# A change to a kernel

A Trainium2 kernel in Tile. Each change is traced through the code before it is run; then its result is given, and at the end why.

## The inputs

From the reference program:

~~~python
D_MODEL = 1024
BATCH = 1
SEQ = 512
DEPTH = 2
GRID_W = 64
CTX_LEN = 256
N_MIXERS = 2
N_HEADS = 16
HEAD_DIM = D_MODEL // N_HEADS
NA_KH = 8
NA_KW = 16
NA_QCB = NA_KW
NA_KCB = 2 * NA_KW
WA_KV_HEADS = 4
WA_GROUPS = N_HEADS // WA_KV_HEADS
WA_WINDOW = 128
WA_BLOCK = 128
D_FF = 2816
FFN_RES = 0.5
ROPE_BASE = 10000.0
N_MOD = 9
ALPHA = (2 * DEPTH) ** 0.25
BETA = (8 * DEPTH) ** -0.25
LN_EPS = 1e-5
NEG_INF = -1e30
N_NA_LAYERS = (DEPTH + 1) // 2
N_WA_LAYERS = DEPTH // 2
kernel_name = "hybrid_natten_swa_macaron_deepnorm"
_drawn_inputs = setup_inputs
def setup_inputs(seed: int = 0) -> dict:
    key = jax.random.key(seed)
    ks = jax.random.split(key, 16)
    f32 = jnp.float32
    dq = N_HEADS * HEAD_DIM
    dkv = WA_KV_HEADS * HEAD_DIM
    def nrm(k, shape, s):
        return jax.random.normal(k, shape, f32) * s
    return {
        "x": nrm(ks[0], (BATCH, SEQ, D_MODEL), 1.0),
        "c": nrm(ks[1], (BATCH, D_MODEL), 1.0),
        "ctx": nrm(ks[2], (BATCH, CTX_LEN, D_MODEL), 1.0),
        "c_ctx": nrm(ks[3], (D_MODEL,), 1.0),
        "w_mod": nrm(ks[4], (DEPTH, D_MODEL, N_MOD * D_MODEL), 0.5 * D_MODEL ** -0.5),
        "b_mod": nrm(ks[5], (DEPTH, N_MOD * D_MODEL), 0.02),
        "ln_g": 1.0 + nrm(ks[6], (DEPTH, 3, D_MODEL), 0.02),
        "ln_b": nrm(ks[7], (DEPTH, 3, D_MODEL), 0.02),
        "ffn_w_in": nrm(ks[8], (DEPTH, 2, D_MODEL, 2 * D_FF), D_MODEL ** -0.5),
        "ffn_w_out": nrm(ks[9], (DEPTH, 2, D_FF, D_MODEL), BETA * D_FF ** -0.5),
        "na_w_qkv": nrm(ks[10], (N_NA_LAYERS, D_MODEL, 3 * dq), D_MODEL ** -0.5),
        "na_w_o": nrm(ks[11], (N_NA_LAYERS, dq, D_MODEL), BETA * dq ** -0.5),
        "na_rpb": nrm(ks[12], (N_NA_LAYERS, N_HEADS, 2 * NA_KH - 1, 2 * NA_KW - 1), 0.1),
        "wa_w_qkv": nrm(ks[13], (N_WA_LAYERS, D_MODEL, dq + 2 * dkv), D_MODEL ** -0.5),
        "wa_w_o": nrm(ks[14], (N_WA_LAYERS, dq, D_MODEL), BETA * dq ** -0.5),
        "wa_sinks": nrm(ks[15], (N_WA_LAYERS, N_HEADS), 0.5),
    }
def setup_inputs(seed=0):
    import zlib
    import numpy as np
    out = dict(_drawn_inputs(seed))
    spreads = {}
    factors = {'ctx': 165.672, 'b_mod': 8.0, 'na_rpb': 58.878, 'wa_sinks': 178.929, 'c_ctx': 3.771}
    for name, (base, spread) in spreads.items():
        noise = np.random.default_rng([zlib.crc32(name.encode()), seed]).standard_normal(out[name].shape)
        drawn = base * np.exp(spread * noise) if base else spread * noise
        out[name] = __import__('jax').numpy.asarray(drawn.astype(out[name].dtype))
    for name, factor in factors.items():
        out[name] = (out[name] * factor).astype(out[name].dtype)
    return out
~~~

## The kernel

This version passes the check below. Parts that the changes do not touch are left out, as marked.

~~~python
import math
from contextlib import ExitStack
import concourse.bass as bass
import concourse.tile as tile
from concourse import mybir
from concourse._compat import with_exitstack
F32 = mybir.dt.float32
F32R = mybir.dt.float32r
BF16 = mybir.dt.bfloat16
I32 = mybir.dt.int32
AF = mybir.ActivationFunctionType
ALU = mybir.AluOpType
AX = mybir.AxisListType
PSUM = bass.MemoryType.PSUM
DRAM = bass.MemoryType.DRAM
P = 128
D = 1024
DT = D // P
NL = 512
NC = 256
NT = NL + NC
FF = 2816
NF = FF // P
NCH = NF // 2
EPS = 1e-5
ALPHA = 4.0 ** 0.25
BIG = 1e30
NH = 16
SLABS = 12
RW = 63
@with_exitstack
def hybrid_kernel(ctx: ExitStack, tc: tile.TileContext, h0, cc, crow, wmod, wmodt, bmod, lnp, wst,
                  rpbp, nmask, sinks, ropec, rmat, ident, wmask, out):
    nc = tc.nc
    cp = ctx.enter_context(tc.tile_pool(name="cp", bufs=1))
    rp = ctx.enter_context(tc.tile_pool(name="rp", bufs=1))
    wp = ctx.enter_context(tc.tile_pool(name="wp", bufs=1))
    tp = ctx.enter_context(tc.tile_pool(name="tp", bufs=1))
    pp = ctx.enter_context(tc.tile_pool(name="pp", bufs=1, space=PSUM))
    dp = ctx.enter_context(tc.tile_pool(name="dp", bufs=1, space=DRAM))
    banks = {"mm": 2, "s": 2, "c": 2, "t": 1, "o": 1}
    def bank(tag, nm):
        return pp.tile([P, 512], F32, tag=tag, name=nm, bufs=banks[tag])
    def t2(nm, tag="t2"):
        return tp.tile([P, 512], F32, tag=tag, name=nm, bufs={"t2": 6, "ln": 2, "sl": 2}[tag])
    c_sb = cp.tile([P, DT, 32], F32, name="c_sb")
    nc.sync.dma_start(c_sb[:], cc[:])
    idn = cp.tile([P, P], F32, name="idn")
    nc.scalar.dma_start(idn[:], ident[:])
    sel = cp.tile([P, 2], F32, name="sel")
    nc.vector.tensor_reduce(out=sel[:], in_=idn[:].rearrange("p (j s) -> p s j", j=4)[:, 0:2, :], axis=AX.X, op=ALU.add)
    bmod_sb = cp.tile([P, 2, 72], F32, name="bmod_sb")
    nc.scalar.dma_start(bmod_sb[:], bmod[:])
    lnp_sb = cp.tile([P, 2, 6, DT], F32, name="lnp_sb")
    nmask_sb = cp.tile([P, 3, 32], F32, name="nmask_sb")
    nsink = cp.tile([P, NH], F32, name="nsink")
    rm_sb = cp.tile([P, P], F32, name="rm_sb")
    onesd = cp.tile([P, P], F32, name="onesd")
    nc.vector.memset(onesd[:], 1.0 / D)
    zero = cp.tile([P, 4], F32, name="zero")
    nc.vector.memset(zero[:], 0.0)
    mod = [cp.tile([P, 72, 2], F32, name=f"mod{i}") for i in range(2)]
    nc.scalar.activation(c_sb[:], c_sb[:], AF.Silu)
    z = [rp.tile([P, NT], F32, name=f"z{d}") for d in range(DT)]
    zl = [t[:, 0:NL] for t in z]
    zspare = rp.tile([P, NL], F32, name="zspare")
    uh = [rp.tile([P, NT], F32R, name=f"uh{d}") for d in range(DT)]
    ul = [rp.tile([P, NT], F32R, name=f"ul{d}") for d in range(DT)]
    def zt(d, c0, c1):
        return zl[d][:, c0:c1] if c1 <= NL else z[d][:, c0:c1]
    wpos, loaded = [0], [None]
    def wunit(slabs=False, again=None):
        i = wpos[0] if again is None else again
        if again is None:
            wpos[0] += 1
        hs, ls = [], []
        for q in range(4):
            nm = f"{i}_{q}" + ("" if again is None else "b")
            raw = wp.tile([P, 512], F32, tag="wr", name=f"wr{nm}", bufs=3)
            loaded[0] = nc.sync.dma_start(raw[:], wst[i, :, q * 512:(q + 1) * 512])
            if slabs:
                hi, lo = [sp.tile([P, 512], F32R, tag="slab", name=f"w{x}{nm}", bufs=SLABS) for x in "hl"]
            else:
                hi, lo = [wp.tile([P, 512], F32R, tag=f"w{x}", name=f"w{x}{nm}", bufs=9) for x in "hl"]
            nc.scalar.copy(hi[:], raw[:])
            nc.gpsimd.tensor_tensor(out=lo[:], in0=raw[:], in1=hi[:].bitcast(F32), op=ALU.subtract)
            hs.append(hi)
            ls.append(lo)
        return hs, ls
    def kw(w, k, c0, c1):
        return [t[k // 2][:, k % 2 * 256 + c0:k % 2 * 256 + c1] for t in w]
    def rw(w, i, c0, c1):
        return [t[c0 // 256][:, i * 256 + c0 % 256:i * 256 + c0 % 256 + c1 - c0] for t in w]
    def mm3(ps, a, b, first, last):
        nc.tensor.matmul(ps, a[0], b[0], start=first, stop=False)
        nc.tensor.matmul(ps, a[0], b[1], start=False, stop=False)
        nc.tensor.matmul(ps, a[1], b[0], start=False, stop=last)
    def mmk(ps, w, m0, c0, c1):
        for k in range(DT):
            mm3(ps, kw(w, k, m0, m0 + P), [t[k][:, c0:c1] for t in (uh, ul)], k == 0, k == DT - 1)
    def gemv(layer, ch, pieces, tag):
        nm = f"{layer}_{ch}"
        ps = bank(tag, f"gm{nm}")
        kt = 0
        for t in pieces:
            for j in range(t.shape[1]):
                q = kt % 4
                nc.tensor.matmul(ps[32 * q:32 * q + 32, :], c_sb[:, kt, :], t[:, j, :], start=kt < 4, stop=kt >= 4,
                                 tile_position=(0, 32 * q))
                kt += 1
        ev = t2(f"gev{nm}")
        nc.scalar.copy(ev[:], ps[:])
        pt = bank(tag, f"gt{nm}")
        for j in range(4):
            nc.tensor.matmul(pt[:, 2 * j:2 * j + 2], ev[:, j * P:(j + 1) * P], sel[:], start=True, stop=True)
        for a in range(2):
            t = ch * 2 + 8 * a if ch < 4 else ch * 4 + 2 * a
            nc.vector.tensor_tensor(out=mod[layer][:, t:t + 2, :], in0=pt[:, 4 * a:4 * a + 4].rearrange("p (t s) -> p t s", s=2),
                                    in1=bmod_sb[:, layer, t:t + 2, None].broadcast_to([P, 2, 2]), op=ALU.add)
    def gemv_bg(layer, ch):
        pieces = []
        for q in range(8):
            t = sp.tile([P, 1, 512], F32, tag="slab", name=f"wm{layer}_{ch}_{q}", bufs=SLABS)
            nc.sync.dma_start(t[:], wmod[ch, q // 4, :, q % 4:q % 4 + 1, :])
            pieces.append(t)
        gemv(layer, ch, pieces, "o")
    bg, last, last_exp = [], [None], [None]
    def gemv_dve(layer, t0, t1):
        cb = []
        def start():
            for i in range(4):
                t = sp.tile([P, 512], F32, tag="slab", name=f"cb{layer}_{t0}_{i}", bufs=SLABS)
                nc.sync.dma_start(t[:], crow[i // 2, i % 2:i % 2 + 1, :].broadcast_to([P, 512]))
                behind(nc.scalar.activation(t[:], t[:], AF.Silu), last_exp[0])
                cb.append(t)
        def products(acc, t, half):
            w = sp.tile([P, 512], F32, tag="slab", name=f"wt{layer}_{t}_{half}", bufs=SLABS)
            nc.sync.dma_start(w[:], wmodt[layer, t, half])
            for st in range(2):
                for q in range(2):
                    junk = t2(f"jk{layer}_{t}_{half}_{st}_{q}", "ln")
                    x = nc.vector.tensor_tensor_reduce(out=junk[:, 0:256], in0=w[:, q * 256:q * 256 + 256],
                                                   in1=cb[2 * st + half][:, q * 256:q * 256 + 256], scale=1.0, scalar=0.0,
                                                   op0=ALU.mult, op1=ALU.add,
                                                   accum_out=acc[:, st, 2 * half + q:2 * half + q + 1])
                    behind(x, last[0])
                    yield
        def steps():
            start()
            for t in range(t0, t1):
                acc = tp.tile([P, 2, 4], F32, tag="gacc", name=f"ga{layer}_{t}", bufs=4)
                for half in range(2):
                    yield from products(acc, t, half)
                nc.vector.tensor_tensor(out=acc[:, :, 0:2], in0=acc[:, :, 0:2], in1=acc[:, :, 2:4], op=ALU.add)
                nc.vector.tensor_tensor(out=acc[:, :, 0:1], in0=acc[:, :, 0:1], in1=acc[:, :, 1:2], op=ALU.add)
                nc.vector.tensor_scalar(out=mod[layer][:, t, :], in0=acc[:, :, 0], scalar1=bmod_sb[:, layer, t:t + 1],
                                        scalar2=None, op0=ALU.add)
        bg.append((8 * (t1 - t0), steps()))
    def tick(n=1):
        for _ in range(n):
            if not bg:
                return
            if next(bg[0][1], "end") == "end":
                bg.pop(0)
    def mvec(layer, m):
        return mod[layer][:, m * 8:m * 8 + 8, :]
    def derive(layer, ln, mlayer, m, q=None):
        nm = f"{layer}_{ln}_{mlayer}_{m}_{q}"
        sl = slice(0, DT) if q is None else slice(q * 2, q * 2 + 2)
        n = sl.stop - sl.start
        sc = cp.tile([P, n, 2], F32, name=f"sc{nm}")
# ... lines 172 to 174 left out
        bi = cp.tile([P, n, 2], F32, name=f"bi{nm}")
# ... lines 176 to 180 left out
        ag = cp.tile([P, DT], F32, name=f"ag{nm}")
        ab = cp.tile([P, DT], F32, name=f"ab{nm}")
# ... lines 183 to 185 left out
    def gate(layer, m, w):
        gt = cp.tile([P, DT, 2], F32, name=f"gt{layer}_{m}")
        nc.vector.tensor_scalar(out=gt[:], in0=mvec(layer, m), scalar1=w, scalar2=None, op0=ALU.mult)
        return gt
    def rows(t):
        return t.rearrange("p (c r) -> p r c", r=8)
    def rowm(t):
        return t.rearrange("p (r c) -> p r c", c=64)
    def mod_out(nm, d, c0, c1, st, prm, rm=False, dd=None):
        sc, bi, ag, ab = prm
        dd = d if dd is None else dd
        n = c1 - c0
        zs = zt(d, c0, c1)
        s1, s2 = sc[:, dd, st:st + 1], bi[:, dd, st:st + 1]
        if nm == "in":
            uf = t2(f"uf{nm}_{d}", "ln" if d < 3 else "t2")
        elif nm == "l0_1":
            uf = gp.tile([P, 256], F32, tag="gs", name=f"uf{nm}_{d}", bufs=6)
        elif n <= 256:
            uf = sp.tile([P, 256], F32, tag="v", name=f"uf{nm}_{d}", bufs=9)
        else:
            uf = sp.tile([P, 512], F32, tag="slab", name=f"uf{nm}_{d}", bufs=SLABS)
        uo, uv, lo, zv = uh[d][:, c0:c1], uf[:, :n], ul[d][:, c0:c1], zs
        if rm:
            uo, uv, lo, zv = rowm(uo), rows(uv), rowm(lo), rows(zs)
        nc.scalar.activation(uf[:, :n], zs, AF.Identity, scale=s1, bias=s2)
        if d in (1, 2, 4, 5, 7):
            hi = nc.scalar.activation(uo, zv, AF.Identity, scale=s1, bias=s2)
        else:
            hi = nc.vector.tensor_scalar(out=uo, in0=zv, scalar1=s1, scalar2=s2, op0=ALU.mult, op1=ALU.add)
        return hi, nc.vector.tensor_tensor(out=lo, in0=uv, in1=uo.bitcast(F32), op=ALU.subtract)
    def keep(d, c0, c1, prm, rm=False):
        zs = zt(d, c0, c1)
        if rm:
            room = zspare[:] if d == 0 else z[d - 1][:, 0:NL]
            nc.gpsimd.tensor_scalar(out=rowm(room), in0=rows(zs), scalar1=prm[2][:, d:d + 1], scalar2=prm[3][:, d:d + 1],
                                    op0=ALU.mult, op1=ALU.add)
            zl[d] = room
        elif prm[2] is None:
            nc.gpsimd.tensor_scalar(out=zs, in0=zs, scalar1=ALPHA, scalar2=0.0, op0=ALU.mult, op1=ALU.add)
        else:
            nc.gpsimd.tensor_scalar(out=zs, in0=zs, scalar1=prm[2][:, d:d + 1], scalar2=prm[3][:, d:d + 1],
                                    op0=ALU.mult, op1=ALU.add)
    def behind(x, y):
        if y is not None and x.ins.engine == y.ins.engine:
            tc.add_manual_dep(x.ins, y.ins.name, mybir.DependencyInfo(
                mybir.DependencyClass.NoSync, mybir.DependencyReason.DATA), reason="order")
    def add(eng, out, a, b):
        eng.tensor_tensor(out=out, in0=a, in1=b, op=ALU.add)
    def rstd(nm, ve, n):
        y, t = [tp.tile([P, 4], F32, tag=x, name=f"{x}{nm}", bufs=2)[:, :n] for x in "yt"]
        nc.vector.tensor_scalar(out=y.bitcast(I32), in0=ve.bitcast(I32), scalar1=-0.5, scalar2=float(0x5F3759DF),
                                op0=ALU.mult, op1=ALU.add)
        for _ in range(3):
            nc.vector.scalar_tensor_tensor(out=t, in0=y, scalar=-0.5, in1=y, op0=ALU.mult, op1=ALU.mult)
            nc.vector.tensor_tensor(out=t, in0=t, in1=ve, op=ALU.mult)
            nc.vector.scalar_tensor_tensor(out=y, in0=t, scalar=1.5, in1=y, op0=ALU.add, op1=ALU.mult)
        return y
    def center(d, c0, c1, pm):
        zs = zt(d, c0, c1)
        nc.vector.tensor_tensor(out=zs, in0=zs, in1=pm, op=ALU.subtract)
        return zs
    def total(nm, n, src, split):
        accs = [t2(f"{nm}_{i}")[:, :n] for i in range(2)]
        for eng, acc, d0, d1 in ((nc.gpsimd, accs[0], 0, split), (nc.vector, accs[1], split, DT)):
            a = src(d0, acc)
            for d in range(d0 + 1, d1):
                if d == DT - 1:
                    add(eng, acc, a, accs[0])
                add(eng, acc, a, src(d, None))
                a = acc
        return accs[1]
    def mean(nm, c0, c1, tag):
        acc = total(f"as{nm}", c1 - c0, lambda d, acc: zt(d, c0, c1), 4)
        pm = bank(tag, f"pm{nm}")[:, :c1 - c0]
        nc.tensor.matmul(pm, onesd[:], acc, start=True, stop=True)
        return pm
    def spread(nm, y, n, tag):
        pr = bank(tag, f"pr{nm}")
        for j in range(n // P):
            x = nc.tensor.matmul(pr[:, j * P:(j + 1) * P], y[:, j:j + 1].broadcast_to([P, P]), idn[:], start=True, stop=True)
        return pr[:, :n], x
    def layer_norm_pe(nm, c0, c1, tags):
# ... lines 269 to 273 left out
        pv = bank(tags[1], f"pv{nm}")
# ... lines 275 to 282 left out
        ve = tp.tile([P, 4], F32, tag="ve", name=f"ve{nm}", bufs=2)[:, :nj]
        nc.vector.tensor_scalar(out=ve, in0=pv[:, :nj], scalar1=EPS, scalar2=None, op0=ALU.add)
        pr, _ = spread(nm, rstd(nm, ve, nj), n, tags[2])
        def norm(d):
            return nc.vector.tensor_tensor(out=zt(d, c0, c1), in0=zt(d, c0, c1), in1=pr, op=ALU.mult)
        return norm
    prev_ln, kept = [None], []
    def layer_norm(nm, c0, c1, tag):
        n = c1 - c0
        nj = n // P
        pm = mean(nm, c0, c1, tag)
        def square(d, acc):
            zs = center(d, c0, c1, pm)
            sq = acc if acc is not None else t2(f"sq{nm}_{d}", "ln")[:, :n]
            nc.scalar.activation(sq, zs, AF.Square)
            return sq
        acc = total(f"aq{nm}", n, square, 3)
        pv = bank(tag, f"pv{nm}")
# ... lines 301 to 303 left out
        ve = tp.tile([P, 4], F32, tag="ve", name=f"ve{nm}", bufs=2)[:, :nj]
        nc.vector.tensor_scalar(out=ve, in0=pv[:, :nj], scalar1=EPS, scalar2=None, op0=ALU.add)
        pr, prev_ln[0] = spread(nm, rstd(nm, ve, nj), n, tag)
        def norm(d):
            return nc.vector.tensor_tensor(out=zt(d, c0, c1), in0=zt(d, c0, c1), in1=pr, op=ALU.mult)
        return norm
    def ln_mod(nm, c0, c1, st, prm, rm, tag):
        norm = layer_norm(nm, c0, c1, tag)
        done = []
        for d in range(DT):
            x = norm(d)
            if d >= 2:
                behind(x, done[d - 2][0])
            if d >= 3:
                behind(x, done[d - 3][1])
            done.append(mod_out(nm, d, c0, c1, st, prm, rm))
        kept.append(lambda: [keep(d, c0, c1, prm, rm) for d in range(DT)])
    def flush():
        while kept:
            kept.pop(0)()
    def accumulate(pd, d, c0, c1, st, gt):
        last[0] = nc.vector.scalar_tensor_tensor(out=zt(d, c0, c1), in0=pd, scalar=gt[:, d, st:st + 1], in1=zt(d, c0, c1),
                                       op0=ALU.mult, op1=ALU.add)
    def ffn(nm, groups, gt, mid, post, units=(), opened={}, head=None, apart=None):
        units = list(units)
        head = head or groups
        def unit(slabs=False):
            return units.pop(0) if units else wunit(slabs)
        def av(w, f, g, gh, gl, ps=None):
            c0, c1, st = g
            n = c1 - c0
            if ps:
                pa, pv = ps
            else:
                pa = bank("mm", f"pa{nm}_{f}_{c0}")
                mmk(pa[:, :n], w, 0, c0, c1)
                pv = bank("c", f"pv{nm}_{f}_{c0}")
                mmk(pv[:, :n], w, P, c0, c1)
            sl = t2(f"sl{nm}_{f}_{c0}", "sl")
            nc.scalar.activation(sl[:, :n], pa[:, :n], AF.Silu)
            nc.vector.tensor_tensor(out=sl[:, :n], in0=pv[:, :n], in1=sl[:, :n], op=ALU.mult)
            nc.scalar.copy(gh[:, c0:c1], sl[:, :n])
            nc.vector.tensor_tensor(out=gl[:, c0:c1], in0=sl[:, :n], in1=gh[:, c0:c1].bitcast(F32), op=ALU.subtract)
        def down(w, ci, gs, g, ticks):
            c0, c1, st = g
            for d in range(DT):
                pd = bank("sst"[d % 3], f"pd{nm}_{ci}_{c0}_{d}")[:, :c1 - c0]
                for i in range(2):
                    mm3(pd, rw(w, i, d * P, (d + 1) * P), [t[:, c0:c1] for t in gs[i]], i == 0, i == 1)
                accumulate(pd, d, c0, c1, st, gts[0])
                if ticks:
                    tick(rate)
        gts = []
        if mid is not None:
            mid()
        gts.append(gt())
        rate = -(-sum(n for n, _ in bg) // (20 * (NCH - 3)))
        for ci in list(range(NCH)) + [("r", NCH - 2)]:
            r = isinstance(ci, tuple)
            i0 = wpos[0]
            late = ci == NCH - 2
            if late:
                again = i0
            w = [wunit(again=again + i) if r else unit(ci == NCH - 1 and i == 2) for i in range(3)]
            cn = f"r{ci[1]}" if r else f"{ci}"
            gs = [[gp.tile([P, NT], F32R, tag="gs", name=f"g{x}{nm}_{cn}_{i}", bufs=6) for x in "hl"] for i in range(2)]
            def avs(*todo):
                for g, i in todo:
                    if ci and ci != NCH - 1 and not r:
                        tick(rate)
                    av(w[i], f"{cn}_{i}", g, *gs[i], opened.get((i, g)) if ci == 0 else None)
            def dn(g):
                down(w[2], cn, gs, g, not r and 0 < ci < NCH - 1)
            if mid is not None and ci == 1:
                bias_tables()
            a, b = groups
            if r:
                avs((b, 0), (b, 1))
                dn(b)
                post(1)
            elif late:
                avs((a, 0), (a, 1))
                dn(a)
            elif ci == NCH - 1:
                avs((a, 0), (a, 1))
                dn(a)
# ... lines 390 to 392 left out
            elif ci == 0 and apart:
                apart()
                avs((head[0], 0), (head[0], 1))
                dn(head[0])
                w[0:2] = [wunit(again=i0 + i) for i in range(2)]
                avs(*[(g, i) for g in head[1:] for i in range(2)])
                for g in head[1:]:
                    dn(g)
            else:
                avs(*([(g, i) for g in head for i in range(2)] if ci == 0 else [(a, 0), (b, 0), (a, 1), (b, 1)]))
                dn(a)
                dn(b)
    def wo_pairs(nm, w, os, groups, gt, tags, base=0):
        for c0, c1, st in groups:
            for d in range(DT):
                pd = bank(tags[d % len(tags)], f"po{nm}_{c0}_{d}")[:, :c1 - c0]
                for i in range(2):
                    mm3(pd, rw(w, i, d * P, (d + 1) * P), [t[:, c0 - base:c1 - base] for t in os[i]], i == 0, i == 1)
                accumulate(pd, d, c0, c1, st, gt)
    evq, trq = [0], [0]
    def evac(out, in_):
        evq[0] += 1
        if evq[0] % 2:
            nc.scalar.copy(out, in_)
        else:
            nc.vector.tensor_copy(out, in_)
    def slab(nm):
        return sp.tile([P, NT], F32R, tag="slab", name=nm, bufs=SLABS)
    LOW, HIGH = slice(0, 64), slice(64, 128)
    def stack_q(q0, q1, c0, c1, src, scale):
        for q, hi, lo in ((q0, LOW, HIGH), (q1, HIGH, LOW)):
            nc.scalar.activation(q[hi, c0:c1], src[hi, :], AF.Copy, scale=scale)
            nc.vector.scalar_tensor_tensor(out=q[lo, c0:c1], in0=src[hi, :], scalar=scale, in1=q[hi, c0:c1].bitcast(F32),
                                           op0=ALU.mult, op1=ALU.subtract)
    def stack_k(k0, k1, kl0, kl1, c0, c1, src):
        for k, kl, own, other in ((k0, kl0, LOW, HIGH), (k1, kl1, HIGH, LOW)):
            nc.scalar.copy(k[own, c0:c1], src[own, :])
            nc.scalar.copy(k[other, c0:c1], src[own, :])
            nc.vector.tensor_tensor(out=kl[own, c0:c1], in0=src[own, :], in1=k[own, c0:c1].bitcast(F32), op=ALU.subtract)
            nc.scalar.copy(kl[other, c0:c1], kl[own, c0:c1].bitcast(F32))
    def scores(ps, q, k, kl, qc, kc):
        nc.tensor.matmul(ps, q[:, qc], k[:, kc], start=True, stop=False)
        nc.tensor.matmul(ps, q[:, qc], kl[:, kc], start=False, stop=True)
    def v_tiles(nm, w, js=range(NT // P), tags=("mm",)):
        res = []
        for j in js:
            ps = bank(tags[j % len(tags)], f"v{nm}_{j}")
            for k in range(DT):
                mm3(ps[:, :256], [t[k][:, j * P:(j + 1) * P] for t in (uh, ul)], kw(w, k, 0, 256), k == 0, k == DT - 1)
            vt = vtile(f"vt{nm}_{j}")
            evac(vt[:], ps[:, :256])
            res.append(vt)
        return res
    def vtile(nm):
        return sp.tile([P, 256], F32, tag="v", name=nm, bufs=9)
    def transpose(nm, p, order, tags):
        trq[0] += 1
        pt = bank(tags[trq[0] % len(tags)], f"tp{nm}")
        for j, s in enumerate(order):
            nc.tensor.transpose(pt[:, j * P:(j + 1) * P], p[:, s * P:(s + 1) * P], idn[:])
        n = len(order) * P
        evac(p[:, :n], pt[:, :n])
        return p
    def pv_mm(po, terms):
        for i, t in enumerate(terms):
            for h in range(2):
                nc.tensor.matmul(po[64 * h:64 * h + 64, :], t[h][0], t[h][1], start=i == 0, stop=i == len(terms) - 1)
    def split_o(oh, ol, po):
        nc.scalar.copy(oh, po)
        nc.vector.tensor_tensor(out=ol, in0=po, in1=oh.bitcast(F32), op=ALU.subtract)
    def scale_p(p, r):
        nc.gpsimd.tensor_scalar(out=p, in0=p, scalar1=r, scalar2=0.0, op0=ALU.mult, op1=ALU.add)
    def small(tag, nm):
        return tp.tile([P, 2], F32, tag=tag, name=nm, bufs=4)
    xd = dp.tile([NH, 8, RW, 8], F32, name="xd")
    yd = dp.tile([NH, 8, 16, RW * 8], F32, name="yd")
    def constants():
        for t, src in ((lnp_sb, lnp), (nmask_sb, nmask), (rm_sb, rmat)):
            behind(nc.sync.dma_start(t[:], src[:]), loaded[0])
        nc.sync.dma_start(nsink[:], sinks[:].broadcast_to([P, NH]))
        nc.vector.tensor_scalar(out=nsink[:], in0=nsink[:], scalar1=-1.0, scalar2=None, op0=ALU.mult)
    def bias_tables():
        for r in range(8):
            behind(nc.sync.dma_start(xd[:, r], rpbp[:, :, 7 - r:15 - r]), loaded[0])
        for h in range(NH):
            nc.sync.dma_start(yd[h], xd[h].rearrange("r c e -> r (c e)")[:, None, :].broadcast_to([8, 16, RW * 8]))
    KS = [0, 64, 192, 256]
    def na_mixer(gt, ctx_ln, post):
        def proj(qd):
            i0 = wpos[0]
            ws = [None, None]
            qk = [[slab(f"n{x}{qd}_{pr}") for x in ("q0", "q1", "k0", "k1", "l0", "l1")] for pr in range(2)]
            def half(pr, c0, c1, again=None):
                if ws[pr] is None or again is not None:
                    ws[pr] = wunit(again=again)
                sl = qk[pr]
                tag = "c" if qd == 0 and pr else "mm"
                ps = bank(tag, f"pq{qd}_{pr}_{c0}")[:, :c1 - c0]
                mmk(ps, ws[pr], 0, c0, c1)
                stack_q(*sl[0:2], c0, c1, ps, -0.125)
                ps = bank(tag, f"pk{qd}_{pr}_{c0}")[:, :c1 - c0]
                mmk(ps, ws[pr], P, c0, c1)
                stack_k(*sl[2:6], c0, c1, ps)
# ... lines 496 to 500 left out
                vt = v_tiles(f"n{qd}", wv, range(4), ("mm", "c"))
                half(0, NL, NT, i0)
                half(1, NL, NT, i0 + 1)
                vt += v_tiles(f"n{qd}", wv, range(4, 6), ("mm", "c"))
# ... lines 505 to 516 left out
        def vcols(t, pr, h):
            return t[:, pr * 128 + h * 64:pr * 128 + h * 64 + 64]
        def lat(qd, pr, st, oh, ol, cbs=range(4)):
# ... lines 520 to 522 left out
            for h in range(2):
                hh = qd * 4 + pr * 2 + h
                nb = gp.tile([P, 3, 256], F32, tag="gs", name=f"nb{hh}_{cbs[0]}", bufs=6)
# ... lines 526 to 583 left out
        def o_tiles(qd):
            return [[gp.tile([P, NT], F32R, tag="gs", name=f"o{x}{qd}_{pr}", bufs=6) for x in "hl"] for pr in range(2)]
        st = proj(0)
# ... lines 587 to 597 left out
        def wo2(i):
            wo_pairs(f"n2_{i}", w2, os, g3[i:i + 1], gt, ("c", "mm"))
        def wo3(i):
            wo_pairs(f"n3_{i}", w3, room[i], g3[i:i + 1], gt, ("c", "mm"), g3[i][0])
        def lat3(i, pr):
            lat(3, pr, st, *room[i][pr], range(2 * i, 2 * i + 2))
        def c3(pr):
            cself(3, pr, st, *room[2][pr])
# ... lines 606 to 618 left out
    mkb = cp.tile([P, 2, P], BF16, name="mkb")
    idb = cp.tile([P, P], BF16, name="idb")
    nc.vector.tensor_copy(idb[:], idn[:])
    def wa_mixer(gt, ctx_ln, post):
        rc = []
        for i in range(2):
            t = gp.tile([P, NL], F32, tag="gs", name=f"rc{i}", bufs=6)
# ... lines 626 to 629 left out
        nc.vector.tensor_copy(mkb[:].rearrange("p a b -> p (a b)"), mk[:, 0:256])
        def rope(nm, ps, scale):
            qe = t2(f"qe{nm}")
            nc.scalar.activation(qe[:], ps[:], AF.Copy, scale=scale)
            pr = bank("mm", f"pr{nm}")
            nc.tensor.matmul(pr[:], rm_sb[:], qe[:], start=True, stop=True)
            sn = t2(f"sn{nm}")
            nc.vector.tensor_tensor(out=sn[:], in0=pr[:], in1=rc[1][:], op=ALU.mult)
            nc.gpsimd.tensor_tensor(out=qe[:], in0=qe[:], in1=rc[0][:], op=ALU.mult)
            nc.vector.tensor_tensor(out=sn[:], in0=qe[:], in1=sn[:], op=ALU.add)
            return sn
# ... lines 641 to 649 left out
        def proj(u):
            w = wunit()
            qs = []
            for i in range(2):
                ps = bank("mm", f"wq{u}_{i}")
                mmk(ps[:], w, i * P, 0, NL)
                sl = [slab(f"wq{u}_{i}_{x}") for x in range(2)]
                stack_q(*sl, 0, NL, rope(f"q{u}_{i}", ps, -0.125), 1.0)
                qs.append(sl)
            return qs
# ... lines 660 to 670 left out
            def sink(h):
                return nsink[:, hd + 4 * h:hd + 4 * h + 1]
# ... lines 673 to 730 left out
                def vcols(t, h):
                    return t[:, (kp * 2 + h) * 64:(kp * 2 + h + 1) * 64]
# ... lines 733 to 737 left out
        def o_tiles(u):
            return [[gp.tile([P, NT], F32R, tag="gs", name=f"wo{x}{u}_{i}", bufs=6) for x in "hl"] for i in range(2)]
# ... lines 740 to 755 left out
    g3 = g1 + g2[1:]
    first, opened = [], []
    def open_av():
        for f in range(2):
            opened.append([(bank("mm", f"pa0a_{f}"), bank("c", f"pv0a_{f}"))] +
                          [(bank("s", "pa0a_b"), bank("s", "pv0a_b"))] * (f == 0))
    def step_av(q, f):
        for (c0, c1, _), ps in zip(g2, opened[f]):
            for i in range(2):
                for k in (2 * q, 2 * q + 1):
                    mm3(ps[i][:, :c1 - c0], kw(first[f], k, i * P, i * P + P), [t[k][:, c0:c1] for t in (uh, ul)],
                        k == 0, k == DT - 1)
    with tc.tile_pool(name="pre", bufs=1) as fp:
        open_av()
        for q in range(4):
            pieces = []
            for i in range(2):
                t = fp.tile([P, 4, 512], F32, tag="wm", name=f"wm0_{q}_{i}", bufs=7)
                nc.sync.dma_start(t[:], wmod[q, i])
                pieces.append(t)
            for d in (2 * q, 2 * q + 1):
                nc.sync.dma_start(z[d][:], h0[:, d, :])
            gemv(0, q, pieces, "ot"[q % 2])
            if q < 2:
# ... lines 780 to 791 left out
        step_av(3, 0)
        step_av(3, 1)
    gp = ctx.enter_context(tc.tile_pool(name="gp", bufs=1))
    sp = ctx.enter_context(tc.tile_pool(name="sp", bufs=1))
    cur = {}
    def lnpost(key, groups, layer, ln, mlayer, m, rm=False, tag="ooo"):
        def post(gi):
            if key not in cur:
                cur[key] = derive(layer, ln, mlayer, m)
            c0, c1, st = groups[gi]
            ln_mod(f"{key}_{gi}", c0, c1, st, cur[key], rm and c1 <= NL, tag[gi])
            if gi == len(groups) - 1:
                flush()
        return post
    def final(gi):
        c0, c1, st = g1[gi]
# ... lines 808 to 817 left out
    def late_gate():
        for ch in (4, 5):
            gemv_bg(0, ch)
        constants()
# ... lines 822 to 830 left out
    gemv_dve(1, 40, 72)
    post3 = lnpost("l3", g2, 1, 0, 1, 3, True)
    ffn("1a", g2, lambda: gate(1, 2, 0.5), None, lambda gi: post3(gi) if gi == 0 else None)
    post4 = lnpost("l4", g1, 1, 1, 1, 6, tag="to")
    wa_mixer(gate(1, 5, 1.0), lambda: post3(1), post4)
    ffn("1b", g1, lambda: gate(1, 8, 0.5), None, final,
        apart=lambda: post4(1))
def _tokens(a):
    return a.T.reshape(DT, P, -1).transpose(1, 0, 2)
def _k_unit(w):
    return w.reshape(DT, P, 256).transpose(1, 0, 2).reshape(P, 2048)
def _r_unit(w):
    return w.reshape(2, P, 4, 256).transpose(1, 2, 0, 3).reshape(P, 2048)
def _layout(np, x, c, ctx, c_ctx, w_mod, b_mod, ln_g, ln_b, ffn_w_in, ffn_w_out,
            na_w_qkv, na_w_o, na_rpb, wa_w_qkv, wa_w_o, wa_sinks):
    f = np.float32
    a = {}
    xg = x[0].reshape(8, 64, D).transpose(1, 0, 2).reshape(NL, D)
    a["h0"] = _tokens(np.concatenate([xg, ctx[0]], 0))
    cc = np.zeros((P, DT, 32), f)
    cc[:, :, 0] = c[0].reshape(DT, P).T
    cc[:, :, 1] = c_ctx.reshape(DT, P).T
    a["cc"] = cc
    a["crow"] = np.stack([c[0], c_ctx]).reshape(2, 2, 512)
    w = w_mod[0].reshape(2, 4, P, 9 * D)
    cols = [np.r_[q * 256:q * 256 + 256, D + q * 256:D + q * 256 + 256] for q in range(4)]
    a["wmod"] = np.stack([w[..., c] for c in cols + [np.r_[2 * D:2 * D + 512], np.r_[2 * D + 512:3 * D]]]).transpose(0, 1, 3, 2, 4)
    a["wmodt"] = w_mod.transpose(0, 2, 1).reshape(2, 72, P, 2, 512).transpose(0, 1, 3, 2, 4)
    a["bmod"] = b_mod.reshape(2, 72, P).transpose(2, 0, 1)
    a["lnp"] = np.stack([ln_g.reshape(6, DT, P), ln_b.reshape(6, DT, P)]).transpose(3, 0, 1, 2)
    units = []
    def ffn_units(i, j):
        for ci in range(NCH):
            for q in (2 * ci, 2 * ci + 1):
                units.append(_k_unit(np.concatenate([ffn_w_in[i, j][:, q * P:(q + 1) * P],
                                                     ffn_w_in[i, j][:, FF + q * P:FF + (q + 1) * P]], 1)))
            units.append(_r_unit(ffn_w_out[i, j][2 * ci * P:2 * (ci + 1) * P]))
    ffn_units(0, 0)
    wq = na_w_qkv[0]
    for qd in range(4):
        for pr in range(2):
            o = (qd * 2 + pr) * P
            units.append(_k_unit(np.concatenate([wq[:, o:o + P], wq[:, D + o:D + o + P]], 1)))
        units.append(_k_unit(wq[:, 2 * D + qd * 256:2 * D + (qd + 1) * 256]))
        if qd:
            units.append(_r_unit(na_w_o[0][(qd - 1) * 256:qd * 256]))
    units.append(_r_unit(na_w_o[0][768:1024]))
    ffn_units(0, 1)
# ... lines 879 to 897 left out
    for v, cb in enumerate((0, 1, 3)):
# ... lines 899 to 924 left out
_NAMES = ["h0", "cc", "crow", "wmod", "wmodt", "bmod", "lnp", "wst", "rpbp", "nmask", "sinks", "ropec", "rmat", "ident", "wmask"]
def kernel(**inputs):
# ... lines 927 to 934 left out
    for name in _NAMES:
        a = _np.ascontiguousarray(lay[name])
        arrays[f"in_{name}_dram"] = a
        args.append(nc.dram_tensor(f"in_{name}_dram", a.shape, _mybir.dt.from_np(a.dtype), kind="ExternalInput").ap())
    args.append(nc.dram_tensor("out_0_dram", (P, DT, NL), F32, kind="ExternalOutput").ap())
# ... lines 940 to 944 left out
~~~

## The check

Each version is built for the chip and then run in the instruction-level simulator with its race detector on. The run must end, and the outputs must be finite and agree with the reference within bounds. A version can fail by a data race, a semaphore race, a deadlock, NaN or inf, wrong values, a read of memory that it has not written, or a refusal by the build. The simulator fills memory that was never written with NaN and refuses most reads of bytes that still belong to an earlier tile. Tile gives a tile its slot at its first write; tiles of one tag take their slots in the order in which the code first writes them, while other ready work may be reordered; a deadlock over slots is found when the kernel is built.

## Change 1, to the kernel above

~~~diff
--- before.py
+++ after.py
@@ -27,6 +27,8 @@
 BIG = 1e30
 NH = 16
 SLABS = 12
+RING = 8
+RAWS = 5
 RW = 63
 @with_exitstack
 def hybrid_kernel(ctx: ExitStack, tc: tile.TileContext, h0, cc, crow, wmod, wmodt, bmod, lnp, wst,
@@ -69,6 +71,22 @@
     def zt(d, c0, c1):
         return zl[d][:, c0:c1] if c1 <= NL else z[d][:, c0:c1]
     wpos, loaded = [0], [None]
+    def raw_quarter(i, q, nm):
+        raw = wp.tile([P, 512], F32, tag="wr", name=f"wr{nm}", bufs=RAWS)
+        loaded[0] = nc.sync.dma_start(raw[:], wst[i, :, q * 512:(q + 1) * 512])
+        return raw
+    def ring_pair(nm):
+        return [wp.tile([P, 512], F32R, tag=f"w{x}", name=f"w{x}{nm}", bufs=RING) for x in "hl"]
+    def split_w(hi, lo, src):
+        nc.scalar.copy(hi[:], src[:])
+        nc.gpsimd.tensor_tensor(out=lo[:], in0=src[:], in1=hi[:].bitcast(F32), op=ALU.subtract)
+    ph, phase_of = {}, [None, ExitStack()]
+    def phase(x):
+        if phase_of[0] != x:
+            phase_of[1].close()
+            ph.clear()
+            phase_of[0] = x
+            ph[x] = phase_of[1].enter_context(tc.tile_pool(name=f"ph{x}", bufs=1, reuse_waits="tile"))
     def wunit(slabs=False, again=None):
         i = wpos[0] if again is None else again
         if again is None:
@@ -76,19 +94,19 @@
         hs, ls = [], []
         for q in range(4):
             nm = f"{i}_{q}" + ("" if again is None else "b")
-            raw = wp.tile([P, 512], F32, tag="wr", name=f"wr{nm}", bufs=3)
-            loaded[0] = nc.sync.dma_start(raw[:], wst[i, :, q * 512:(q + 1) * 512])
+            raw = raw_quarter(i, q, nm)
             if slabs:
-                hi, lo = [sp.tile([P, 512], F32R, tag="slab", name=f"w{x}{nm}", bufs=SLABS) for x in "hl"]
+                hi, lo = [ph["S"].tile([P, 512], F32R, tag="slab", name=f"w{x}{nm}", bufs=SLABS) for x in "hl"]
             else:
-                hi, lo = [wp.tile([P, 512], F32R, tag=f"w{x}", name=f"w{x}{nm}", bufs=9) for x in "hl"]
-            nc.scalar.copy(hi[:], raw[:])
-            nc.gpsimd.tensor_tensor(out=lo[:], in0=raw[:], in1=hi[:].bitcast(F32), op=ALU.subtract)
+                hi, lo = ring_pair(nm)
+            split_w(hi, lo, raw)
             hs.append(hi)
             ls.append(lo)
         return hs, ls
     def kw(w, k, c0, c1):
         return [t[k // 2][:, k % 2 * 256 + c0:k % 2 * 256 + c1] for t in w]
+    def bw(w, k, m):
+        return [t[m * 2 + k // 4][:, k % 4 * P:k % 4 * P + P] for t in w]
     def rw(w, i, c0, c1):
         return [t[c0 // 256][:, i * 256 + c0 % 256:i * 256 + c0 % 256 + c1 - c0] for t in w]
     def mm3(ps, a, b, first, last):
@@ -98,6 +116,9 @@
     def mmk(ps, w, m0, c0, c1):
         for k in range(DT):
             mm3(ps, kw(w, k, m0, m0 + P), [t[k][:, c0:c1] for t in (uh, ul)], k == 0, k == DT - 1)
+    def mmb(ps, w, m, c0, c1):
+        for k in range(DT):
+            mm3(ps, bw(w, k, m), [t[k][:, c0:c1] for t in (uh, ul)], k == 0, k == DT - 1)
     def gemv(layer, ch, pieces, tag):
         nm = f"{layer}_{ch}"
         ps = bank(tag, f"gm{nm}")
@@ -120,42 +141,36 @@
     def gemv_bg(layer, ch):
         pieces = []
         for q in range(8):
-            t = sp.tile([P, 1, 512], F32, tag="slab", name=f"wm{layer}_{ch}_{q}", bufs=SLABS)
+            t = t2(f"wm{layer}_{ch}_{q}").rearrange("p (a b) -> p a b", a=1)
             nc.sync.dma_start(t[:], wmod[ch, q // 4, :, q % 4:q % 4 + 1, :])
             pieces.append(t)
         gemv(layer, ch, pieces, "o")
     bg, last, last_exp = [], [None], [None]
     def gemv_dve(layer, t0, t1):
-        cb = []
-        def start():
-            for i in range(4):
-                t = sp.tile([P, 512], F32, tag="slab", name=f"cb{layer}_{t0}_{i}", bufs=SLABS)
-                nc.sync.dma_start(t[:], crow[i // 2, i % 2:i % 2 + 1, :].broadcast_to([P, 512]))
-                behind(nc.scalar.activation(t[:], t[:], AF.Silu), last_exp[0])
-                cb.append(t)
-        def products(acc, t, half):
-            w = sp.tile([P, 512], F32, tag="slab", name=f"wt{layer}_{t}_{half}", bufs=SLABS)
+        acc = tp.tile([P, 48, 2, 2], F32, tag="gacc", name=f"ga{layer}_{t0}", bufs=1)[:, 0:t1 - t0]
+        def products(t, half, cb):
+            w = ph["T"].tile([P, 512], F32, tag="wt", name=f"wt{layer}_{t}_{half}", bufs=2)
             nc.sync.dma_start(w[:], wmodt[layer, t, half])
             for st in range(2):
-                for q in range(2):
-                    junk = t2(f"jk{layer}_{t}_{half}_{st}_{q}", "ln")
-                    x = nc.vector.tensor_tensor_reduce(out=junk[:, 0:256], in0=w[:, q * 256:q * 256 + 256],
-                                                   in1=cb[2 * st + half][:, q * 256:q * 256 + 256], scale=1.0, scalar=0.0,
-                                                   op0=ALU.mult, op1=ALU.add,
-                                                   accum_out=acc[:, st, 2 * half + q:2 * half + q + 1])
-                    behind(x, last[0])
-                    yield
+                junk = t2(f"jk{layer}_{t}_{half}_{st}", "ln")
+                x = nc.vector.tensor_tensor_reduce(out=junk[:], in0=w[:], in1=cb[st][:], scale=1.0, scalar=0.0,
+                                                   op0=ALU.mult, op1=ALU.add, accum_out=acc[:, t - t0, half, st:st + 1])
+                behind(x, last[0])
+                yield
         def steps():
-            start()
-            for t in range(t0, t1):
-                acc = tp.tile([P, 2, 4], F32, tag="gacc", name=f"ga{layer}_{t}", bufs=4)
-                for half in range(2):
-                    yield from products(acc, t, half)
-                nc.vector.tensor_tensor(out=acc[:, :, 0:2], in0=acc[:, :, 0:2], in1=acc[:, :, 2:4], op=ALU.add)
-                nc.vector.tensor_tensor(out=acc[:, :, 0:1], in0=acc[:, :, 0:1], in1=acc[:, :, 1:2], op=ALU.add)
-                nc.vector.tensor_scalar(out=mod[layer][:, t, :], in0=acc[:, :, 0], scalar1=bmod_sb[:, layer, t:t + 1],
-                                        scalar2=None, op0=ALU.add)
-        bg.append((8 * (t1 - t0), steps()))
+            for half in range(2):
+                cb = []
+                for st in range(2):
+                    t = ph["T"].tile([P, 512], F32, tag="cb", name=f"cb{layer}_{t0}_{half}_{st}", bufs=2)
+                    nc.sync.dma_start(t[:], crow[st, half:half + 1, :].broadcast_to([P, 512]))
+                    behind(nc.scalar.activation(t[:], t[:], AF.Silu), last_exp[0])
+                    cb.append(t)
+                for t in range(t0, t1):
+                    yield from products(t, half, cb)
+            nc.vector.tensor_tensor(out=acc[:, :, 0, :], in0=acc[:, :, 0, :], in1=acc[:, :, 1, :], op=ALU.add)
+            nc.vector.tensor_tensor(out=mod[layer][:, t0:t1, :], in0=acc[:, :, 0, :],
+                                    in1=bmod_sb[:, layer, t0:t1, None].broadcast_to([P, t1 - t0, 2]), op=ALU.add)
+        bg.append((4 * (t1 - t0), steps()))
     def tick(n=1):
         for _ in range(n):
             if not bg:
@@ -202,9 +217,9 @@
         elif nm == "l0_1":
             uf = gp.tile([P, 256], F32, tag="gs", name=f"uf{nm}_{d}", bufs=6)
         elif n <= 256:
-            uf = sp.tile([P, 256], F32, tag="v", name=f"uf{nm}_{d}", bufs=9)
+            uf = ph["S"].tile([P, 256], F32, tag="v", name=f"uf{nm}_{d}", bufs=9)
         else:
-            uf = sp.tile([P, 512], F32, tag="slab", name=f"uf{nm}_{d}", bufs=SLABS)
+            uf = ph["S"].tile([P, 512], F32, tag="slab", name=f"uf{nm}_{d}", bufs=SLABS)
         uo, uv, lo, zv = uh[d][:, c0:c1], uf[:, :n], ul[d][:, c0:c1], zs
         if rm:
             uo, uv, lo, zv = rowm(uo), rows(uv), rowm(lo), rows(zs)
@@ -336,9 +351,9 @@
                 pa, pv = ps
             else:
                 pa = bank("mm", f"pa{nm}_{f}_{c0}")
-                mmk(pa[:, :n], w, 0, c0, c1)
+                mmb(pa[:, :n], w, 0, c0, c1)
                 pv = bank("c", f"pv{nm}_{f}_{c0}")
-                mmk(pv[:, :n], w, P, c0, c1)
+                mmb(pv[:, :n], w, 1, c0, c1)
             sl = t2(f"sl{nm}_{f}_{c0}", "sl")
             nc.scalar.activation(sl[:, :n], pa[:, :n], AF.Silu)
             nc.vector.tensor_tensor(out=sl[:, :n], in0=pv[:, :n], in1=sl[:, :n], op=ALU.mult)
@@ -354,12 +369,127 @@
                 if ticks:
                     tick(rate)
         gts = []
+        nb = groups[-1][1] // 256
+        n2 = nb * P
+        def half(t, h):
+            return t[:, 0:nb * 256].rearrange("p (a s b) -> p s a b", s=2, b=P)[:, h]
+        def as_half(t):
+            return t.rearrange("p (a b) -> p a b", b=P)
+        ts = [[[None, None] for _ in range(4)] for _ in range(3)]
+        def sums():
+            saved = dp.tile([2, 4, P, n2], F32, name=f"sv{nm}")
+            for j in range(4):
+                for x, t in enumerate((uh, ul)):
+                    nc.sync.dma_start(saved[x, j].rearrange("p (a b) -> p a b", b=P), half(t[j], 1).bitcast(F32))
+                x1, x2, x3, x4 = [t2(f"x{nm}_{j}_{i}")[:, 0:n2] for i in range(4)]
+                def op(eng, out, a, b, o):
+                    a, b = [half(y[0], y[1]).bitcast(F32) if isinstance(y, tuple) else as_half(y) for y in (a, b)]
+                    eng.tensor_tensor(out=as_half(out), in0=a, in1=b, op=o)
+                k = j + 4
+                op(nc.vector, x1, (uh[j], 1), (uh[j], 0), ALU.subtract)
+                op(nc.vector, x1, x1, (ul[j], 1), ALU.add)
+                op(nc.vector, x1, x1, (ul[j], 0), ALU.subtract)
+                op(nc.gpsimd, x3, (uh[k], 1), (uh[j], 1), ALU.subtract)
+                op(nc.gpsimd, x3, x3, (ul[k], 1), ALU.add)
+                op(nc.gpsimd, x3, x3, (ul[j], 1), ALU.subtract)
+                op(nc.vector, x2, (uh[k], 1), x1, ALU.subtract)
+                op(nc.vector, x2, x2, (ul[k], 1), ALU.add)
+                op(nc.vector, x4, x2, (uh[k], 0), ALU.subtract)
+                op(nc.vector, x4, x4, (ul[k], 0), ALU.subtract)
+                for i, x in enumerate((x1, x2, x3)):
+                    hi, lo = [ph["T"].tile([P, 384], F32R, tag=f"T{i}{j}{y}", name=f"T{nm}_{i}_{j}{y}", bufs=1)[:, 0:n2] for y in "hl"]
+                    nc.scalar.copy(hi, x)
+                    nc.vector.tensor_tensor(out=lo, in0=x, in1=hi.bitcast(F32), op=ALU.subtract)
+                    ts[i][j] = [as_half(hi), as_half(lo)]
+                nc.scalar.copy(half(uh[j], 1), as_half(x4))
+                nc.vector.tensor_tensor(out=half(ul[j], 1), in0=as_half(x4), in1=half(uh[j], 1).bitcast(F32), op=ALU.subtract)
+            return saved
+        def restore(saved):
+            for j in range(4):
+                for x, t in enumerate((uh, ul)):
+                    nc.gpsimd.dma_start(half(t[j], 1), saved[x, j].rearrange("p (a b) -> p a b", b=P))
+        def quarters():
+            u = wpos[0]
+            wpos[0] += 1
+            a11, a12, a21, a22 = [raw_quarter(u, q, f"{u}_{q}") for q in range(4)]
+            def tt(eng, n, a, b, o):
+                t = t2(f"S{u}_{n}")
+                eng.tensor_tensor(out=t[:], in0=a[:], in1=b[:], op=o)
+                return t
+            def pair(n, src):
+                hi, lo = ring_pair(f"{u}_{n}")
+                split_w(hi, lo, src)
+                return hi, lo
+            out = [pair("a11", a11), pair("a12", a12)]
+            s1 = tt(nc.vector, 1, a21, a22, ALU.add)
+            out.append(pair("s1", s1))
+            s2 = tt(nc.vector, 2, s1, a11, ALU.subtract)
+            out.append(pair("s2", s2))
+            out.append(pair("a22", a22))
+            s3 = tt(nc.gpsimd, 3, a11, a21, ALU.subtract)
+            s4 = tt(nc.gpsimd, 4, a12, s2, ALU.subtract)
+            out.append(pair("s4", s4))
+            out.append(pair("s3", s3))
+            return out
+        def seven(un, gh, gl):
+            w = quarters()
+            plain = [[[half(t[h4 * 4 + k], h) for t in (uh, ul)] for k in range(4)] for h4, h in ((0, 0), (1, 0), (1, 1), (0, 1))]
+            b11, b21, b22, x4 = plain
+            def product(ps, ws, b, first):
+                out = as_half(ps[:, 0:n2])
+                for k in range(4):
+                    mm3(out, [t[:, k * P:(k + 1) * P] for t in ws], b[k], first and k == 0, k == 3)
+            def kept(n, ps, pool_t):
+                nc.scalar.copy(pool_t, ps[:, 0:n2])
+                return pool_t
+            y1, y2 = [t2(f"y{un}_{i}", "sl")[:, 0:n2] for i in range(2)]
+            y45 = gp.tile([P, NT], F32, tag="gs", name=f"y45{un}", bufs=6)
+            y4, y5 = y45[:, 0:n2], y45[:, n2:2 * n2]
+            z0 = bank("mm", f"z0{un}")
+            product(z0, w[0], b11, True)
+            kept(1, z0, y1)
+            z2 = bank("o", f"z2{un}")
+            product(z2, w[1], b21, True)
+            nc.vector.tensor_tensor(out=y1, in0=z2[:, 0:n2], in1=y1, op=ALU.add)
+            nc.scalar.activation(y1, y1, AF.Silu)
+            z1 = bank("c", f"z1{un}")
+            product(z1, w[2], ts[0], True)
+            kept(5, z1, y5)
+            product(z0, w[3], ts[1], False)
+            kept(2, z0, y2)
+            z3 = bank("o", f"z3{un}")
+            product(z3, w[4], x4, True)
+            kept(4, z3, y4)
+            product(z1, w[5], b22, False)
+            nc.vector.tensor_tensor(out=y2, in0=z1[:, 0:n2], in1=y2, op=ALU.add)
+            nc.scalar.activation(y2, y2, AF.Silu)
+            product(z0, w[6], ts[2], False)
+            for h, (y, x, o) in enumerate(((y4, y1, ALU.subtract), (y5, y2, ALU.add))):
+                nc.vector.tensor_tensor(out=y, in0=z0[:, 0:n2], in1=y, op=o)
+                nc.vector.tensor_tensor(out=y, in0=y, in1=x, op=ALU.mult)
+                nc.scalar.copy(half(gh, h), as_half(y))
+                nc.vector.tensor_tensor(out=half(gl, h), in0=as_half(y), in1=half(gh, h).bitcast(F32), op=ALU.subtract)
         if mid is not None:
             mid()
         gts.append(gt())
         rate = -(-sum(n for n, _ in bg) // (20 * (NCH - 3)))
         for ci in list(range(NCH)) + [("r", NCH - 2)]:
             r = isinstance(ci, tuple)
+            if not r and 0 < ci < NCH - 2:
+                gs = [[gp.tile([P, NT], F32R, tag="gs", name=f"g{x}{nm}_{ci}_{i}", bufs=6) for x in "hl"] for i in range(2)]
+                for i in range(2):
+                    seven(f"{nm}_{ci}_{i}", *gs[i])
+                    tick(2 * rate)
+                if ci == NCH - 3:
+                    restore(saved)
+                w = [None, None, wunit()]
+                for g in ([(0, NL, 0)] if nb == 2 else groups):
+                    down(w[2], f"{ci}", gs, g, True)
+                if mid is not None and ci == 1:
+                    bias_tables()
+                continue
+            if ci == NCH - 2:
+                phase("S")
             i0 = wpos[0]
             late = ci == NCH - 2
             if late:
@@ -369,13 +499,9 @@
             gs = [[gp.tile([P, NT], F32R, tag="gs", name=f"g{x}{nm}_{cn}_{i}", bufs=6) for x in "hl"] for i in range(2)]
             def avs(*todo):
                 for g, i in todo:
-                    if ci and ci != NCH - 1 and not r:
-                        tick(rate)
                     av(w[i], f"{cn}_{i}", g, *gs[i], opened.get((i, g)) if ci == 0 else None)
             def dn(g):
-                down(w[2], cn, gs, g, not r and 0 < ci < NCH - 1)
-            if mid is not None and ci == 1:
-                bias_tables()
+                down(w[2], cn, gs, g, ci == NCH - 2)
             a, b = groups
             if r:
                 avs((b, 0), (b, 1))
@@ -402,6 +528,9 @@
                 avs(*([(g, i) for g in head for i in range(2)] if ci == 0 else [(a, 0), (b, 0), (a, 1), (b, 1)]))
                 dn(a)
                 dn(b)
+            if ci == 0:
+                phase("T")
+                saved = sums()
     def wo_pairs(nm, w, os, groups, gt, tags, base=0):
         for c0, c1, st in groups:
             for d in range(DT):
@@ -417,7 +546,7 @@
         else:
             nc.vector.tensor_copy(out, in_)
     def slab(nm):
-        return sp.tile([P, NT], F32R, tag="slab", name=nm, bufs=SLABS)
+        return ph["S"].tile([P, NT], F32R, tag="slab", name=nm, bufs=SLABS)
     LOW, HIGH = slice(0, 64), slice(64, 128)
     def stack_q(q0, q1, c0, c1, src, scale):
         for q, hi, lo in ((q0, LOW, HIGH), (q1, HIGH, LOW)):
@@ -444,7 +573,7 @@
             res.append(vt)
         return res
     def vtile(nm):
-        return sp.tile([P, 256], F32, tag="v", name=nm, bufs=9)
+        return ph["S"].tile([P, 256], F32, tag="v", name=nm, bufs=9)
     def transpose(nm, p, order, tags):
         trq[0] += 1
         pt = bank(tags[trq[0] % len(tags)], f"tp{nm}")
@@ -763,7 +892,7 @@
         for (c0, c1, _), ps in zip(g2, opened[f]):
             for i in range(2):
                 for k in (2 * q, 2 * q + 1):
-                    mm3(ps[i][:, :c1 - c0], kw(first[f], k, i * P, i * P + P), [t[k][:, c0:c1] for t in (uh, ul)],
+                    mm3(ps[i][:, :c1 - c0], bw(first[f], k, i), [t[k][:, c0:c1] for t in (uh, ul)],
                         k == 0, k == DT - 1)
     with tc.tile_pool(name="pre", bufs=1) as fp:
         open_av()
@@ -792,7 +921,7 @@
         step_av(3, 0)
         step_av(3, 1)
     gp = ctx.enter_context(tc.tile_pool(name="gp", bufs=1))
-    sp = ctx.enter_context(tc.tile_pool(name="sp", bufs=1))
+    ctx.callback(lambda: phase_of[1].close())
     cur = {}
     def lnpost(key, groups, layer, ln, mlayer, m, rm=False, tag="ooo"):
         def post(gi):
@@ -839,6 +968,11 @@
     return a.T.reshape(DT, P, -1).transpose(1, 0, 2)
 def _k_unit(w):
     return w.reshape(DT, P, 256).transpose(1, 0, 2).reshape(P, 2048)
+def _stack1(ws):
+    import numpy
+    return numpy.stack(ws, 1)
+def _b_unit(a, v):
+    return _stack1([w.reshape(2, 4, P, P).transpose(2, 0, 1, 3) for w in (a, v)]).reshape(P, 2048)
 def _r_unit(w):
     return w.reshape(2, P, 4, 256).transpose(1, 2, 0, 3).reshape(P, 2048)
 def _layout(np, x, c, ctx, c_ctx, w_mod, b_mod, ln_g, ln_b, ffn_w_in, ffn_w_out,
@@ -862,8 +996,7 @@
     def ffn_units(i, j):
         for ci in range(NCH):
             for q in (2 * ci, 2 * ci + 1):
-                units.append(_k_unit(np.concatenate([ffn_w_in[i, j][:, q * P:(q + 1) * P],
-                                                     ffn_w_in[i, j][:, FF + q * P:FF + (q + 1) * P]], 1)))
+                units.append(_b_unit(ffn_w_in[i, j][:, q * P:(q + 1) * P], ffn_w_in[i, j][:, FF + q * P:FF + (q + 1) * P]))
             units.append(_r_unit(ffn_w_out[i, j][2 * ci * P:2 * (ci + 1) * P]))
     ffn_units(0, 0)
     wq = na_w_qkv[0]
~~~

### Trace

1. Inventory.
- Constants RING 8 (was 9) and RAWS 5 (was 3). New helpers `raw_quarter`, `ring_pair`, `split_w`, and `phase`, which swaps pools "S" and "T".
- `wunit` moves to the helpers; `bw`/`mmb` read a new weight layout.
- `gemv_bg` pieces move from slab to `t2` (6 slots). `gemv_dve` gets one `gacc` tile and `cb`/`wt` in "T".
- `mod_out`, `slab`, `vtile` move to `ph["S"]`.
- `ffn` gains `half`, `sums`, `restore`, `quarters`, `seven`, using banks mm, c, o and tags sl, gs, t2. Trips 1..8 use seven products.
- The tick points, the place of `bias_tables`, `step_av` and the host `_b_unit` change.

2. Layout. `_b_unit` gives (p, m, h4, k, col), so quarter q = 2m+h4 holds four 128-column blocks. `bw` reads `t[m * 2 + k // 4][:, k % 4 * P...]`. For k=5, m=1 that is quarter 3, block 1: rows 640..767 of v. This is correct. `a11,a12,a21,a22` are a-low, a-high, v-low, v-high.

3. Algebra of `sums`.
- x1 = B12-B11. x3 = B22-B12. x2 = B22-x1. x4 = x2-B21.
- Each uses hi plus lo with matching signs. For x1 the terms are uh1-uh0+ul1-ul0.
- x4 goes into half 1 of `uh[j]`, j<4. `plain` reads (0,1) as x4 and (1,1) as B22, which is untouched.

4. Algebra of `seven`, with w = a11, a12, s1, s2, a22, s4, s3.
- z0=P1; y1=P1+P2=C11. z1=P5 and y5=P5.
- z0+=s2·T2 gives U2, saved in y2. z3=a22·x4=P4, in y4.
- z1+=s4·B22, so y2=U2+P5+P3=C12. z0+=s3·T3=U3.
- y4=U3-P4=C21 and y5=U3+P5=C22. They multiply silu(C11) and silu(C12), halves 0 and 1. This is right.

5. Does resuming a bank after a read lose the sum? `first and k == 0` starts z0 once, and later products have start false. The Trainium skill's PSUM page says a matmul without `first_mm` adds where the bit is set, that `last_mm` has no effect, and that a synchronised read in mid-group is allowed. The same 384 (or 256) columns are used each time and no other group is in that bank. By that page's rules for the chip, the sum is kept.

6. Shapes. nb is 3 for groups ending at 768, so n2=384, fitting a 512-column bank; y45 has 768 columns = 2·384. With groups ending at 512, nb=2 and n2=256. The halves are alternate 128-column blocks, and `half(gh, h)` restores the order. Context blocks 512..767 pair only with each other, so their large magnitudes do not contaminate latent columns. The down pass reads contiguous columns and picks st by group; for nb=2 it uses (0,512,0). The definition of g1/g2 is left out, but `range(2)` uses and `zl` agree with this.

7. Overwritten operand. `sums` first saves `half(t[j], 1)` to `saved`, then writes it. The trip-0 products that read uh/ul come earlier in the code, so Tile orders them. `restore` runs at ci=8 after both sevens and before the late `av`. Its destination is F32R from an F32 source, a cast DMA. The Trainium skill's DMA page makes casts SWDGE only, and the issuer is gpsimd. The save bitcasts to F32 on sync, so no cast occurs there. Values are already rounded, so nothing is lost.

8. Can the ring of 8 deadlock?
- A seven takes 7 pairs in the order in which products consume them; later ones wait only for earlier products.
- Trip 0 has w[0], w[1] = 8, and w[2] takes w[0]'s slots after its last `av`.
- In `apart`, w[2] plus the reloaded w[0] = 8, and the reloaded w[1] follows `av(g,0)`.
- NCH-1 keeps w[0], w[1] = 8 while w[2] lies in slabs.
- Nine slots never held three whole units either. The projection order is partly left out.
- Raw: four live, five slots.

9. `gemv_bg`: 8 pieces over 6 slots. Piece 6 waits for matmul kt=0, which needs only piece 0. It closes. The evacuation `ev` also waits only on earlier matmuls.

10. Other slots. gs: y45, gh, gl twice per trip = 6, each previous holder finished by earlier work. sl: y1, y2 = 2. In o, z3 waits for the read of z2, which depends on nothing later. t2 in `sums`: x1,x3,x2,x4, with 6 slots. No cycle appears.

11. Does a tick reach `ph["T"]` after it is closed? Trips 1..8 give 4·rate from sevens and 16·rate from down: 160·rate. `gemv_dve(1,40,72)` yields 128, rate 1, and ends at tick 129. A full 160 would leave only the tail, reached in trip 9's down, and that tail touches acc, `bmod_sb` and mod, not `ph["T"]`. The other calls are left out. `gacc` holds 48 columns; 32 are used here.

12. `ph["S"]` before it exists? Trip 0 of the first ffn uses `t2`, gp and wp. `late_gate` runs `gemv_bg`, now on `t2`. Mixers and `apart` run after NCH-2 of an earlier ffn opened "S". Each phase closes before the next is entered, and the callback closes the last before gp. A leftover use of `sp` in unseen lines cannot be judged.

13. Space.
- Phase S is 12·3072+9·1024 = 46080. Phase T is 24·1536+4·2048 = 45056.
- wp is 21·2048 both before and after, 43008.
- z, zspare, uh, ul: 75776. t2/ln/sl: 20480. gs: 18432. Sum with S: 203776.
- Visible constants are about 5952; gates and derives about 1472; `gacc` 768 (was 128); y, t, ve 192.
- That gives about 212160 against about 208 KiB, before softmax scalars of unseen tags. Growth is 640 bytes. The total cannot be formed exactly, so this stays a risk.

14. Operands. Each new vector op has at most one PSUM input: `in0=z0`, `in1=y`. gpsimd touches only SBUF. F32R tiles feeding matmuls are written as F32R. Precision: the products keep the three-term split, and T and S are formed in fp32, so error grows by a small factor.

15. Weighing. Algebra, layout, ring, ticks and phases close. The riskiest new access is the overwritten half of `uh[j]`/`ul[j]`, closed by `restore(saved)` at ci NCH-3 before the late `av`. Residual risks are the tight SBUF total and unseen lines; the forecast is a pass.

Verdict before the run: it passes the check (chance of passing: 72 in 100).

### Result

The version deadlocked.

~~~text
DeadlockException: Deadlock detected!
Tile wh50_0b_11857 (needed by I-11859, InstTensorCopy from kernel.py::81) is waiting for a slot of tag 'wh' of pool 'wp' (bufs=8); all of that tag's slots are held by wh49_0b_11833, wh49_1b_11839, wh49_2b_11845, wh49_3b_11851, wh51_0_11403, wh51_1_11409, wh51_2_11415, wh51_3_11421.
Tile wr52_1_12358 (needed by I-12359, InstDMACopy from kernel.py::76) is waiting for a slot of tag 'wr' of pool 'wp' (bufs=5); all of that tag's slots are held by wr50_0b_11855, wr50_1b_11861, wr50_2b_11867, wr50_3b_11873, wr52_0_12356.
Tile pd0b_0_256_5_12139 (needed by I-12140, InstMatmult from kernel.py::113) is waiting for a slot of tag 't' of pool 'pp' (bufs=1); all of that tag's slots are held by pd0b_0_256_2_12115.
Tile wt1_2_0_12708 (needed by I-12709, InstDMACopy from kernel.py::153) is waiting for a slot of tag 'wt' of pool 'phT' (bufs=2); all of that tag's slots are held by wt1_0_0_12513, wt1_1_0_12670.
Tile cb1_0_1_0_14585 (needed by I-14586, InstDMACopy from kernel.py::165) is waiting for a slot of tag 'cb' of pool 'phT' (bufs=2); all of that tag's slots are held by cb1_0_0_0_12507, cb1_0_0_1_12510.
Tile pd0b_0_256_3_12123 (needed by I-12124, InstMatmult from kernel.py::113) is waiting for a slot of tag 's' of pool 'pp' (bufs=2); all of that tag's slots are held by pd0b_0_256_0_12099, pd0b_0_256_1_12107.
If the tiles on a line above must be live at the same time, raise bufs= for their tag or give some of them another tag.
  line 1073, in kernel: with _tile.TileContext(nc, schedule_with_timeline_sim=True) as tc:
~~~

## Why change 1 failed

Another version passed the same check. Against the failing version (the hunks that bear on the fault; one other is left out):

~~~diff
--- before.py
+++ after.py
@@ -520,7 +507,7 @@
                 apart()
                 avs((head[0], 0), (head[0], 1))
                 dn(head[0])
-                w[0:2] = [wunit(again=i0 + i) for i in range(2)]
+                w = [wunit(again=i0 + i) for i in range(3)]
                 avs(*[(g, i) for g in head[1:] for i in range(2)])
                 for g in head[1:]:
                     dn(g)
~~~

The reload in ffn `0b`'s first trip cannot get its weight slots. The units are 49, 50 and 51. After `dn(head[0])`, `w[0:2] = [wunit(again=i0 + i) for i in range(2)]` reloads 49 and 50 but keeps 51.

The four quarters of 51 and the four of 49b fill `RING = 8`, so `wh50_0b` waits. Unit 51 is held for the later `dn(g)` calls. 49b is held because `avs(*[(g, i) for g in head[1:] for i in range(2)])` still needs it. With two groups left (likely 256 and 512, from `g3 = g1 + g2[1:]`), the order is (256,0), (256,1), (512,0). The `mm` bank of (256,1) must be first written before that of (512,0), and that write needs 50b. The cycle closes. The `pd`, `wr`, `wt` and `cb` lines are likely backlog.

The check gives the order: tiles of one tag are first written in code order; beside that, a slot stays held until the last access to its tile.

The passing kernel had a ninth slot. In the `_k_unit` layout quarter 0 of unit 50 opens both the `mm` and `c` banks, so (512,0) could likely run and free 49b.

The repair `for i in range(3)` reloads 51 as well. The old 51 ends at `dn(head[0])` and gives 50b its slots. That is a cure. The one hunk left out is not printed, so it cannot be judged here; the printed one alone changes who holds the slots named in the message.

On a chip. The build stops while the instructions are being ordered, so no program exists and nothing reaches a chip.

The trace in hindsight. Step 8 failed. It wrote "w[2] plus the reloaded w[0] = 8, and the reloaded w[1] follows `av(g,0)`", which treats `head[1:]` as one group. That holds where `head` defaults to the two groups of `g1`, as in the printed `1b` call. The separate `head` argument, the loop `for g in head[1:] for i in range(2)` and `g3 = g1 + g2[1:]` point to a three-group case. There (g,0) of the second remaining group comes after (g,1) of the first, so 49b outlives the request for 50b.

The step also waved the ring off with "Nine slots never held three whole units either". It did not ask what the one spare slot did under the old layout. Step 2 verified the new layout's values, but not that the first `pv` matmul now needs quarter 2 rather than quarter 0.

Step 10's "No cycle appears" covered only `seven`, `sums` and the tags there. Step 15 repeated the error when it listed the ring among the things that close, and it named the overwritten half of `uh[j]`/`ul[j]` as the riskiest access instead of the reload in `apart`. Step 13's space risk did not occur: this build reported slots, and the passing version, with the same pool sizes in the shown lines, fits.

To carry over. When a weight ring shrinks or the order of quarters in a unit changes, list for every reload the units still held and their last reader, with each group of the longest group list run by hand. Ask also which quarter opens each PSUM bank.
